# A change to a kernel

A Trainium2 kernel in Tile for eight cores. Each change is traced through the code before it is run; then its result is given, and at the end why.

## The inputs

From the reference program:

~~~python
D_MODEL = 1024
BATCH = 1
SEQ = 512
DEPTH = 2
N_EVEN = (DEPTH + 1) // 2
N_ODD = DEPTH // 2
EPS = 1e-6
N_MOD = 6
ATTN_WIDTH = D_MODEL // 2
HEAD_DIM = 64
N_HEADS = ATTN_WIDTH // HEAD_DIM
Q_PER_KV = 4
N_KV_HEADS = N_HEADS // Q_PER_KV
KV_WIDTH = N_KV_HEADS * HEAD_DIM
WINDOW = 128
BLOCK = 128
CONV_WIDTH = D_MODEL - ATTN_WIDTH
CONV_K = 3
IN_WIDTH = ATTN_WIDTH + 2 * KV_WIDTH + 3 * CONV_WIDTH
SPLITS = (ATTN_WIDTH,
          ATTN_WIDTH + KV_WIDTH,
          ATTN_WIDTH + 2 * KV_WIDTH,
          ATTN_WIDTH + 2 * KV_WIDTH + CONV_WIDTH,
          ATTN_WIDTH + 2 * KV_WIDTH + 2 * CONV_WIDTH)
MIX_OUT_WIDTH = ATTN_WIDTH + CONV_WIDTH
POOL_SIZES = (2, 4, 8, 16)
N_POOL_GROUPS = len(POOL_SIZES)
POOL_GROUP = D_MODEL // N_POOL_GROUPS
N_EXPERTS = 16
N_EXPERT_GROUPS = 4
EXPERTS_PER_GROUP = N_EXPERTS // N_EXPERT_GROUPS
TOP_K = 2
EXPERT_FF = 256
kernel_name = "hybrid_swa_conv_pool_grouped_moe_adaln"
_drawn_inputs = setup_float32
def setup_float32(seed: int = 0) -> dict:
    key = jax.random.key(0)
    ks = jax.random.split(key, 20)
    f32 = jnp.float32
    nrm = lambda k, shape, sc: jax.random.normal(k, shape, f32) * sc
    return {
        "x": nrm(ks[0], (BATCH, SEQ, D_MODEL), 1.0),
        "c": nrm(ks[1], (BATCH, D_MODEL), 1.0),
        "w_ada": nrm(ks[2], (DEPTH, D_MODEL, N_MOD * D_MODEL), 0.5 * D_MODEL ** -0.5),
        "b_ada": nrm(ks[3], (DEPTH, N_MOD * D_MODEL), 0.02),
        "norm_mix": 1.0 + nrm(ks[4], (DEPTH, D_MODEL), 0.05),
        "norm_ffn": 1.0 + nrm(ks[5], (DEPTH, D_MODEL), 0.05),
        "w_in": nrm(ks[6], (N_EVEN, D_MODEL, IN_WIDTH), D_MODEL ** -0.5),
        "w_out": nrm(ks[7], (N_EVEN, MIX_OUT_WIDTH, D_MODEL), MIX_OUT_WIDTH ** -0.5),
        "sinks": nrm(ks[8], (N_EVEN, N_HEADS), 0.5),
        "conv_w": nrm(ks[9], (N_EVEN, CONV_K, CONV_WIDTH), CONV_K ** -0.5),
        "w_pool": nrm(ks[10], (N_ODD, N_POOL_GROUPS, POOL_GROUP, POOL_GROUP), POOL_GROUP ** -0.5),
        "pool_scale": 1.0 + nrm(ks[11], (N_ODD, D_MODEL), 0.1),
        "w_router": nrm(ks[12], (D_MODEL, N_EXPERTS), D_MODEL ** -0.5),
        "b_router": nrm(ks[13], (N_EXPERTS,), 0.01),
        "w_gate": nrm(ks[14], (DEPTH, N_EXPERTS, D_MODEL, EXPERT_FF), D_MODEL ** -0.5),
        "w_up": nrm(ks[15], (DEPTH, N_EXPERTS, D_MODEL, EXPERT_FF), D_MODEL ** -0.5),
        "w_down": nrm(ks[16], (DEPTH, N_EXPERTS, EXPERT_FF, D_MODEL), EXPERT_FF ** -0.5),
        "norm_final": 1.0 + nrm(ks[17], (D_MODEL,), 0.05),
    }
def setup_float32(seed=0):
    import zlib
    import numpy as np
    out = dict(_drawn_inputs(seed))
    spreads = {}
    factors = {'sinks': 3.131}
    for name, (base, spread) in spreads.items():
        noise = np.random.default_rng([zlib.crc32(name.encode()), seed]).standard_normal(out[name].shape)
        drawn = base * np.exp(spread * noise) if base else spread * noise
        out[name] = __import__('jax').numpy.asarray(drawn.astype(out[name].dtype))
    for name, factor in factors.items():
        out[name] = (out[name] * factor).astype(out[name].dtype)
    return out
def setup_inputs():
    return {k: jnp.asarray(v).astype(jnp.bfloat16) for k, v in setup_float32(0).items()}
~~~

## The kernel

This version passes the check below. Parts that the changes do not touch are left out, as marked.

~~~python
from contextlib import ExitStack
import ml_dtypes
import numpy as np
import concourse.bass as bass
from concourse import mybir
BF = mybir.dt.bfloat16
F32 = mybir.dt.float32
I32 = mybir.dt.int32
U32 = mybir.dt.uint32
ALU = mybir.AluOpType
ACTF = mybir.ActivationFunctionType
X = mybir.AxisListType.X
GROUPS = [list(range(8))]
ALL8 = ("core_a", "core_b", "hbm")
EPS = 1e-6
NEG = -1.0e30
CAP = 32
ROUNDS = (0, 32)
FORCE = 0
SHARED = {"wada0": "s_wada", "wada1": "s_wada", "x": "s_x", "ysend": "s_x", "uT": "s_ut", "htok": "s_ut", "ht2": "s_ut",
          "hid": "s_hid", "junk1": "s_hid", "cu": "s_cu", "xh": "s_cu", "win": "s_win", "sqf": "s_win", "wins": "s_wins", "hn": "s_wins", "junk0": "s_h4", "h4": "s_h4",
          "cgs": "s_cgs", "h2": "s_cgs", "xoT": "s_h3", "h3": "s_h3", "sq": "s_sq", "hb": "s_hb", "gb": "s_gb",
          "fb_00": "s_cgs", "fb_01": "s_h3", "fb_mix": "s_cgs", "fb_10": "s_h4", "fb_11": "s_h3"}
def _order(tc, a, b, sync):
    cls = mybir.DependencyClass.Sync if sync else mybir.DependencyClass.NoSync
    tc.add_manual_dep(a.ins, b.ins.name, mybir.DependencyInfo(cls, mybir.DependencyReason.DATA), reason="order")
class _InOrder:
    def __init__(self, tc, engine):
        self.tc, self.engine, self.last, self.active = tc, engine, None, True
    def __getattr__(self, name):
        call = getattr(self.engine, name)
        def run(*args, **kw):
            inst = call(*args, **kw)
            if self.last is not None and self.active:
                _order(self.tc, inst, self.last, False)
            self.last = inst
            return inst
        return run
def input_shard_spec():
    return {
        "c": (None, ALL8),
        "w_ada": (None, ALL8, None),
        "w_gate": (None, ALL8, None, None),
        "w_up": (None, ALL8, None, None),
        "w_down": (None, ALL8, None, None),
    }
def _tables():
# ... lines 48 to 54 left out
    t["iotap"] = np.tile(slot.reshape(-1), (128, 1))
# ... lines 56 to 58 left out
    t["iotap2"] = np.tile(p2.reshape(-1), (128, 1))
    t["iota4"] = np.tile(np.arange(4), (128, 1))
    t["iota64"] = np.tile(np.arange(4) * 64, (128, 1))
# ... lines 62 to 65 left out
    t["mlt"] = np.tile(mlt.reshape(-1), (128, 1))
# ... lines 67 to 76 left out
def _attn_bias():
    i = np.arange(128)[:, None]
    j = np.arange(256)[None, :]
    dist = i + 128 - j
    ok = (dist >= 0) & (dist < 128)
    out = np.zeros((8, 128, 256), np.float32)
    for h in range(8):
        out[h] = np.where(ok, dist * 2.0 ** (-(h + 1.0)), -NEG)
    return out.reshape(8 * 128, 256)
# ... lines 86 to 101 left out
def kernel(tc, ins, outs):
    nc = tc.nc
    G, SP = nc.gpsimd, nc.sync
    T, V, S = _InOrder(tc, nc.tensor), _InOrder(tc, nc.vector), _InOrder(tc, nc.scalar)
    GO = _InOrder(tc, nc.gpsimd)
    out = outs[0]
    with tc.sbuf_pool(name="sb", bufs=1) as sb, tc.sbuf_pool(name="wk", bufs=2) as wk, \
            tc.psum_pool(name="pb", bufs=5) as pb, tc.psum_pool(name="pm", bufs=3) as pm:
        seen = {}
        def st(shape, dt, name):
            k = seen.get(name, 0)
            seen[name] = k + 1
            return sb.tile(shape, dt, name="%s_%d" % (name, k), tag=SHARED.get(name, "%s@%d" % (name, k)))
        def big(shape, dt=F32):
            return pb.tile(shape, dt, name="big", tag="big")
        def small(shape, dt=F32):
            return pm.tile(shape, dt, name="small", tag="small")
        def after(a, b, sync=True):
            _order(tc, a, b, sync)
        queue = []
        def load(depth=3, gate=None, **kw):
            d = SP.dma_start(**kw)
            if queue:
                after(d, queue[-1], sync=False)
            if depth and len(queue) >= depth:
                after(d, queue[-depth])
            if gate is not None:
                after(d, gate)
            if depth:
                queue.append(d)
            return d
# ... lines 133 to 136 left out
        yrcv = [[st([128, 1024], BF, "yr") for _ in range(2)] for _ in range(2)]
# ... lines 138 to 141 left out
        def open_exchange(landing):
            own = ExitStack()
            exch["cc"] = own.enter_context(tc.collective(replica_groups=GROUPS, shared_outs=[t[:] for t in landing],
                                                         sems=len(landing)))
            exch["sems"] = list(exch["cc"].sems)
            return own
        def send(dst, src, **pattern):
            sem = exch["sems"].pop(0)
            inc = exch["cc"].remote_dma_broadcast_einops(dst, src, remote_sem=sem, **pattern)
            exch["cc"].wait_inc(sem, inc, acquire=[dst])
# ... lines 152 to 157 left out
        S.dma_start(out=c_sb[:], in_=ins["c"][0, :].rearrange("(p o) -> p o", o=1))
        S.dma_start(out=ident_t[:], in_=ctab_d[:, 0:128])
        x_sb = st([128, 4, 1024], BF, "x")
        wada0 = st([128, 6144], BF, "wada0")
        def ldx(i):
            load(20, out=x_sb[:, i, :], in_=ins["x"][0, i * 128:(i + 1) * 128, :])
        def ldada0(i, **kw):
            load(out=wada0[:, i * 1024:(i + 1) * 1024], in_=ins["w_ada"][0, :, i * 1024:(i + 1) * 1024], **kw)
# ... lines 166 to 171 left out
        onesc = onesc_t[:]
# ... lines 173 to 200 left out
        w_in = ins["w_in"][0]
        def ldwin(m, lo, o, gate=None):
            load(20, gate=gate, out=win[:, :, m, lo:lo + 64], in_=w_in[:, bass.ds(o, 64)].rearrange("(k p) c -> p k c", p=128))
        ldwin(0, 0, pid * 64)
# ... lines 205 to 234 left out
        wd = st([128, 2, 2, 2, 1024], BF, "wd")
        def ldup(l, gate=None):
            for k in range(0, 8, 4):
                for e in range(2):
                    load(out=wg[:, l, e, k:k + 4], gate=gate,
                         in_=ins["w_gate"][l, e, k * 128:(k + 4) * 128, :].rearrange("(k p) f -> p k f", p=128))
                    gate = None
                    load(out=wu[:, l, e, k:k + 4], in_=ins["w_up"][l, e, k * 128:(k + 4) * 128, :].rearrange("(k p) f -> p k f", p=128))
        def lddown(l, gate=None):
            for e in range(2):
                for f in range(2):
                    load(out=wd[:, l, e, f], gate=gate, in_=ins["w_down"][l, e, f * 128:(f + 1) * 128, :])
                    gate = None
        def cbs(k, p=128):
            return cb[0:p, off[k][0] - 128:off[k][1] - 128]
        ident = ident_t[:]
        dummy = st([128, 1], F32, "dummy")
        S.activation(out=dummy[:], in_=zer[:, 0:1], func=ACTF.Tanh)
        def warm(n, w=512):
            if not T.active:
                return
            ps = small([128, 512])
            for _ in range(n):
                T.matmul(ps[:, 0:w], lhsT=zer[:, 0:128], rhs=zer[:, 0:w], start=True, stop=True)
        def rsqrt(dst, mean, on_pool=False):
            p = dst.shape[0]
            t = wk.tile([p, 1], F32, name="rs_t")
            (GO if on_pool else V).tensor_scalar(out=t[:], in0=mean, scalar1=EPS, scalar2=None, op0=ALU.add)
            GO.tensor_tensor(out=dst, in0=t[:], in1=mhalf[0:p, :], op=ALU.pow)
        cth = st([128, 1], F32, "cth")
        S.activation(out=cth[:], in_=c_sb[:], func=ACTF.Tanh, scale=0.5)
# ... lines 266 to 277 left out
        def ada_part(k, l, w, c0, c1):
            n = c1 - c0
            ps = small([128, n, 2])
            for i in range(n):
                T.matmul(ps[:, i, :], lhsT=w[:, (c0 + i) * 128:(c0 + i + 1) * 128], rhs=chl[:], start=True, stop=True)
            part = st([128, n], F32, "adap")
            part0_red.append(V.tensor_reduce(out=part[:], in_=ps[:], axis=X, op=ALU.add))
            return part
        def ada_join(k, l, c0, c1):
            msl = mod[:, l * 48 + c0:l * 48 + c1]
            V.tensor_reduce(out=msl, in_=ada_in[k][:].rearrange("p r n -> p n r"), axis=X, op=ALU.add)
            V.tensor_tensor(out=msl, in0=msl, in1=badaT[:, l * 48 + c0:l * 48 + c1], op=ALU.add)
        def md(l, j):
            return mod[:, l * 48 + j * 8:l * 48 + j * 8 + 8]
        def scale_of(l, j, gcol, name):
            t = st([128, 8], F32, name)
            V.scalar_tensor_tensor(out=t[:], in0=md(l, j), scalar=1.0, in1=gam[:, gcol:gcol + 8], op0=ALU.add, op1=ALU.mult)
            return t
# ... lines 296 to 299 left out
        def moments(i):
            q = wk.tile([128, 2], F32, name="half_ss")
# ... lines 302 to 309 left out
            else:
# ... lines 311 to 315 left out
                GO.tensor_tensor(out=ss0[:, i:i + 1], in0=q[:, 0:1], in1=q[:, 1:2], op=ALU.add)
            rsqrt(rstd0[:, i:i + 1], ss0[:, i:i + 1], on_pool=True)
        def xtile(i):
            V.tensor_scalar(out=diag[:, i, :], in0=ident, scalar1=rstd0[:, i:i + 1], scalar2=None, op0=ALU.mult)
            pss = []
            for hf in range(2):
                ps = big([128, 4, 128])
                for k in range(4):
                    dt = hf * 4 + k
                    T.matmul(ps[:, k, :], lhsT=x_sb[:, i, dt * 128:(dt + 1) * 128], rhs=diag[:, i, :], start=True, stop=True)
                pss.append(ps)
            return pss
        def xput(i, pss):
            for hf in range(2):
                o = uT[:, hf * 4:hf * 4 + 4, i * 128:(i + 1) * 128]
                (V.tensor_copy(o, pss[hf][:]) if hf else S.copy(out=o, in_=pss[hf][:]))
        moments(0)
        moments(1)
# ... lines 334 to 340 left out
        xput(1, p1)
        tpa = small([128, 96], BF)
        T.transpose(tpa[:], rowsA[:], ident[0:96, 0:96])
        tpb = small([128, 48], BF)
        T.transpose(tpb[:], rowsB[:], ident[0:48, 0:48])
        warm(3)
        p2 = xtile(2)
        warm(2)
        moments(3)
        S.copy(out=badaT[:], in_=tpa[:])
        S.copy(out=gam[:], in_=tpb[:])
        ada_join(0, 0, 0, 16)
        a1_0 = scale_of(0, 1, 0, "a1_0")
        b1b = st([128, 8], BF, "b1b")
        V.tensor_copy(b1b[:], md(0, 0))
        p3 = xtile(3)
        xput(2, p2)
        wins = st([128, 8, 3, 128], BF, "wins")
        def scale_win(lo, hi):
            for dt in range(8):
                if dt % 2 == 0:
                    V.tensor_scalar(out=wins[:, dt, lo:hi], in0=win[:, dt, lo:hi], scalar1=a1_0[:, dt:dt + 1], scalar2=None, op0=ALU.mult)
                else:
                    S.activation(out=wins[:, dt, lo:hi], in_=win[:, dt, lo:hi], func=ACTF.Copy, scale=a1_0[:, dt:dt + 1])
        scale_win(0, 2)
        xput(3, p3)
        scale_win(2, 3)
        pbp = small([128, 3])
        for m in range(3):
            for dt in range(8):
# ... lines 371 to 405 left out
        def project(hh, m):
            c0, c1 = hh * 256, hh * 256 + 256
            ps = big([128, 256])
            for dt in range(8):
                T.matmul(ps[:], lhsT=wins[:, dt, m, :], rhs=uT[:, dt, c0:c1], start=(dt == 0), stop=(dt == 7))
            if m == 0:
                S.activation(out=qT[:, c0:c1], in_=ps[0:64, :], func=ACTF.Identity, scale=-0.125, bias=nqb[0:64, :])
                S.activation(out=bgs[64:128, c0:c1], in_=ps[64:128, :], func=ACTF.Identity, bias=pbs[64:128, 0:1])
            elif m == 1:
                V.tensor_scalar(out=kT[:, c0:c1], in0=ps[0:64, :], scalar1=pbs[0:64, 1:2], scalar2=None, op0=ALU.add)
                S.activation(out=cgs[64:128, c0:c1], in_=ps[64:128, :], func=ACTF.Identity, bias=pbs[64:128, 1:2])
            else:
                S.activation(out=vT[:, c0:c1], in_=ps[0:64, :], func=ACTF.Identity, bias=pbs[0:64, 2:3])
            return ps
        def conv_in(hh, ps):
            c0, c1 = hh * 256, hh * 256 + 256
            V.scalar_tensor_tensor(out=cu[64:128, 2 + c0:2 + c1], in0=ps[64:128, :], scalar=pbs[64:128, 2:3],
                                   in1=cgs[64:128, c0:c1], op0=ALU.add, op1=ALU.mult)
        def conv_out(hh):
            c0, c1 = hh * 256, hh * 256 + 256
            ps = big([128, 256])
            for k in range(3):
                T.matmul(ps[:], lhsT=diagc[:, k, :], rhs=cu[:, c0 + k:c1 + k], start=(k == 0), stop=(k == 2))
            return ps
        def gate_conv(hh, ps):
            c0, c1 = hh * 256, hh * 256 + 256
            V.tensor_tensor(out=catT[64:128, c0:c1], in0=ps[64:128, :], in1=bgs[64:128, c0:c1], op=ALU.mult)
        prob = {}
        def scores(b):
            k0 = 0 if b else 128
            ps = big([128, 256])
            T.matmul(ps[:, k0:], lhsT=qT[:, b * 128:(b + 1) * 128], rhs=kT[:, (b - 1) * 128 + k0:(b + 1) * 128],
                     start=True, stop=True)
            s = scb[b % 2]
            V.tensor_tensor_reduce(out=s[:, k0:256], in0=ps[:, k0:], in1=abias[:, k0:], scale=1.0, scalar=nsink[:, 0:1],
                                   op0=ALU.add, op1=ALU.min, accum_out=nmx[:, b:b + 1])
            p = st([128, 257], BF, "prob")
            S.activation(out=p[:, k0:], in_=s[:, k0:], func=ACTF.Exp, scale=-1.0, bias=nmx[:, b:b + 1],
                         accum_out=sm[:, b:b + 1])
            prob[b] = p
        def values(hh):
            sl = slice(2 * hh, 2 * hh + 2)
            psv = small([128, 2, 64], BF)
            for i, b in enumerate((2 * hh, 2 * hh + 1)):
                T.transpose(psv[:, i, :], vT[:, b * 128:(b + 1) * 128], ident[0:64, 0:64])
            S.copy(out=vtok[:, sl, :], in_=psv[:])
        def normalise(b):
            k0 = 0 if b else 128
            V.reciprocal(out=rden[:, b:b + 1], in_=sm[:, b:b + 1])
            pn = st([128, 256], BF, "pn")
            V.tensor_scalar(out=pn[:, k0:], in0=prob[b][:, k0:256], scalar1=rden[:, b:b + 1], scalar2=None, op0=ALU.mult)
            prob[b] = pn
        def weigh_in(hh):
            for b in (2 * hh, 2 * hh + 1):
                k0 = 0 if b else 128
                pn = prob[b]
                pt = small([128, 256], BF)
                if b:
                    T.transpose(pt[:, 0:128], pn[:, 0:128], ident)
                T.transpose(pt[:, 128:256], pn[:, 128:256], ident)
                pT = wk.tile([128, 256], BF, name="pT")
                (V.tensor_copy(pT[:, k0:], pt[:, k0:]) if b % 2 else S.copy(out=pT[:, k0:], in_=pt[:, k0:]))
                prob[b] = pT
        def weigh_out(hh):
            pss = []
            for b in (2 * hh, 2 * hh + 1):
                pT = prob[b]
                ov = small([64, 128])
                if b:
                    T.matmul(ov[:], lhsT=vtok[:, b - 1, :], rhs=pT[:, 0:128], start=True, stop=False)
                T.matmul(ov[:], lhsT=vtok[:, b, :], rhs=pT[:, 128:256], start=(b == 0), stop=True)
                pss.append(ov)
            return pss
        def gather(hh, pss):
            for i, b in enumerate((2 * hh, 2 * hh + 1)):
                S.copy(out=catT[0:64, b * 128:(b + 1) * 128], in_=pss[i][:])
        project(0, 0)
        project(0, 1)
        xa = project(0, 2)
        scores(0)
        scores(1)
        normalise(0)
        conv_in(0, xa)
        normalise(1)
        project(1, 0)
        project(1, 1)
        weigh_in(0)
        values(0)
        scores(2)
        scores(3)
        xb = project(1, 2)
        normalise(2)
        normalise(3)
        conv_in(1, xb)
        c0 = conv_out(0)
        w0 = weigh_out(0)
        values(1)
        weigh_in(1)
        gate_conv(0, c0)
        gather(0, w0)
        c1 = conv_out(1)
        w1 = weigh_out(1)
        gate_conv(1, c1)
        gather(1, w1)
        part1 = ada_part(1, 0, wada0, 16, 48)
        send(cat[:], catT[:].rearrange("p (s t) -> p s t", s=8), rearrange="R p S f -> S p R f")
        send(ada_in[1][:], part1[:], repeat="R p f -> S p R f")
        def moe_consts(l):
            a2 = scale_of(l, 4, 16 + 8 * l, "a2")
            w = st([128, 8, 16], F32, "wrp")
            GO.tensor_tensor(out=w[:], in0=wr_f[:], in1=a2[:].unsqueeze(2).to_broadcast([128, 8, 16]), op=ALU.mult)
            mc[l] = [a2, w, None]
        def moe_bias_in(l):
            b2 = st([128, 8, 2], BF, "b2hl")
            V.tensor_copy(b2[:, :, 0], md(l, 3))
            V.tensor_tensor(out=b2[:, :, 1], in0=md(l, 3), in1=b2[:, :, 0], op=ALU.subtract)
            mc[l][2] = b2
        def moe_bias(l):
            b2 = mc[l][2]
            ps = small([64, 16])
            for dt in range(8):
                for j in range(2):
                    T.matmul(ps[:], lhsT=b2[:, dt, j:j + 1].to_broadcast([128, 64]), rhs=wr_b[:, dt, :],
                             start=(dt == 0 and j == 0), stop=(dt == 7 and j == 1))
            mc[l][2] = ps
        def moe_bias_out(l):
            k = st([64, 16], F32, "cst")
            V.tensor_copy(k[:], mc[l][2][:])
            mc[l][2] = k
        mc = {}
        xoT = st([128, 8, 64], F32, "xoT")
        for hf in range(2):
            ps = small([128, 4, 64], BF)
            for k in range(4):
                dt = hf * 4 + k
                T.transpose(ps[:, k, :], xo[:, dt * 128:(dt + 1) * 128], ident[0:64, 0:64])
            S.copy(out=xoT[:, hf * 4:hf * 4 + 4, :], in_=ps[:])
        warm(1)
        ada_join(1, 0, 16, 48)
        moe_consts(0)
        moe_bias_in(0)
        def square(h, sq, hf, cast):
            hs = h[:, hf * 4:hf * 4 + 4, :]
            S.activation(out=sq[:, hf * 4:hf * 4 + 4], in_=hs if cast else hs.unsqueeze(2).to_broadcast([128, 4, 2, 64]),
                         func=ACTF.Square, scale=1.0 / 32)
        def residual(ps2, base, gcol, name, cast=True, both=False):
            h = st([128, 8, 64], F32, name)
            sq = None if cast is None else st([128, 8, 64] if cast else [128, 8, 2, 64], BF, "sq" if cast else "sqf")
            hb = st([128, 8, 64], BF, "hb") if cast else None
            for hf in range(2):
                t = wk.tile([128, 4, 64], F32, name="res_t")
                if both and hf:
                    for k in range(4):
                        S.activation(out=t[:, k, :], in_=ps2[hf][:, k, :], func=ACTF.Copy, scale=gcol[:, 4 + k:5 + k])
                else:
                    V.tensor_tensor(out=t[:], in0=ps2[hf][:], in1=gcol[:, hf * 4:hf * 4 + 4].unsqueeze(2).to_broadcast([128, 4, 64]), op=ALU.mult)
                V.tensor_tensor(out=h[:, hf * 4:hf * 4 + 4, :], in0=t[:], in1=base[:, hf * 4:hf * 4 + 4, :], op=ALU.add)
                if sq is not None:
                    square(h, sq, hf, cast)
            if cast:
                for hf in range(2):
                    S.copy(out=hb[:, hf * 4:hf * 4 + 4, :], in_=h[:, hf * 4:hf * 4 + 4, :])
            return h, sq, hb
        def token_rstd(sq, name):
            ps = small([64, 1])
            for dt in range(8):
                T.matmul(ps[:], lhsT=sq[:, dt, :], rhs=onesc, start=(dt == 0), stop=(dt == 7))
            r = st([64, 1], F32, name + "r")
            rsqrt(r[:], ps[:])
            return r
        def to_tokens(hb):
            pair = []
            for hf in range(2):
                ps = small([64, 4, 128], BF)
                for k in range(4):
                    T.transpose(ps[:, k, :], hb[:, hf * 4 + k, :], ident)
                pair.append(ps)
            return pair
        def moe(l, h, sq, hb, mid=None, tail=None, n_warm=0, base=None):
            a2, wrp, cst = mc[l]
            raw = small([64, 16])
            msq = small([64, 1])
            def logit(dt):
                T.matmul(raw[:], lhsT=h[:, dt, :], rhs=wrp[:, dt, :], start=(dt == 0), stop=(dt == 7))
            def power(dt):
                T.matmul(msq[:], lhsT=sq[:, dt, :], rhs=onesc, start=(dt == 0), stop=(dt == 7))
            warm(5, 128)
            for dt in range(4):
                logit(dt)
            for dt in range(4):
                power(dt)
            logit(4)
            for dt in range(4, 8):
                power(dt)
            logit(5)
            logit(6)
            logit(7)
            rstd = st([64, 1], F32, "rstd")
            if T.active:
                moe_bias_out(l)
                cst = mc[l][2]
            rsqrt(rstd[:], msq[:])
            lg = st([64, 16], F32, "lg")
            V.scalar_tensor_tensor(out=lg[:], in0=raw[:], scalar=rstd[:, 0:1], in1=cst[:], op0=ALU.mult, op1=ALU.add)
            th = st([64, 16], F32, "th")
            th_i = S.activation(out=th[:], in_=lg[:], func=ACTF.Tanh, scale=0.5)
            htok = st([64, 1024], BF, "htok")
            pst = to_tokens(hb)
            S.copy(out=htok[:, 0:512], in_=pst[0][:].rearrange("p a b -> p (a b)"))
            S.copy(out=htok[:, 512:1024], in_=pst[1][:].rearrange("p a b -> p (a b)"))
            warm(14, 128)
            bi = st([64, 16], F32, "bi")
            V.scalar_tensor_tensor(out=bi[:], in0=th[:], scalar=0.5, in1=br_h[:], op0=ALU.mult, op1=ALU.add)
            b3 = bi[:].rearrange("p (g j) -> p g j", g=4)
            bi_i = b3.unsqueeze(2).to_broadcast([64, 4, 4, 4])
            bi_j = b3.unsqueeze(3).to_broadcast([64, 4, 4, 4])
            pair = st([64, 4, 16], F32, "pair")
            V.tensor_tensor(out=pair[:].rearrange("p g (j i) -> p g j i", j=4), in0=bi_i, in1=bi_j, op=ALU.add)
            gs8 = gs8s[l]
            offd = pair[:, :, 1:16].rearrange("p g (a b) -> p g a b", a=3)[:, :, :, 0:4]
# ... lines 626 to 630 left out
            oh = st([64, 4], BF, "oh")
            V.tensor_tensor(out=oh[:], in0=cbs("iota4", 64), in1=ix8[:, 0:1].to_broadcast([64, 4]), op=ALU.is_equal)
            cum = small([64, 4])
            T.matmul(cum[:], lhsT=cbs("ones", 1), rhs=cbs("iota64", 1), start=True, stop=False)
            T.matmul(cum[:], lhsT=cbs("upper", 64), rhs=oh[:], start=False, stop=True)
            slot = st([64, 1], F32, "slot")
            sj = st([64, 4], F32, "sj")
            V.tensor_tensor_reduce(out=sj[:], in0=cum[:], in1=oh[:], scale=1.0, scalar=0.0, op0=ALU.mult, op1=ALU.add,
                                   accum_out=slot[:])
            if base is not None:
                V.tensor_scalar(out=slot[:], in0=slot[:], scalar1=-1.0 * base, scalar2=None, op0=ALU.add)
            Pr = st([64, 128], BF, "Pr")
            V.tensor_scalar(out=Pr[:], in0=cbs("iotap", 64), scalar1=slot[:, 0:1], scalar2=rstd[:, 0:1],
                            op0=ALU.is_equal, op1=ALU.mult)
            warm(5, 128)
            mine = []
            xss = []
            for q in range(4):
                xs = big([128, 2, 128])
                for k in range(2):
                    dt = q * 2 + k
                    T.matmul(xs[:, k, :], lhsT=htok[:, dt * 128:(dt + 1) * 128], rhs=Pr[:], start=True, stop=True)
                xss.append(xs)
            for hf in range(2):
                py = wk.tile([128, 8, 4, CAP], BF, name="pay")
                for k in (0, 2, 1, 3):
                    dt = hf * 4 + k
                    o = py[:, :, k, :].rearrange("p (g h) s -> p g h s", g=4)
                    i_ = xss[dt // 2][:, k % 2, :].rearrange("p (g s) -> p g s", g=4).unsqueeze(2).to_broadcast([128, 4, 2, 32])
                    if k < 2:
                        last = V.tensor_scalar(out=o, in0=i_, scalar1=a2[:, dt:dt + 1], scalar2=md(l, 3)[:, dt:dt + 1],
                                               op0=ALU.mult, op1=ALU.add)
                        mine.append(last)
                    else:
                        act = S.activation(out=o, in_=i_, func=ACTF.Identity, scale=a2[:, dt:dt + 1],
                                           bias=md(l, 3)[:, dt:dt + 1])
                        for v in mine[-2:]:
                            tc.declare_no_dep(act.ins, v.ins, reason="other columns of the payload")
# ... lines 669 to 675 left out
            P = st([64, 128], BF, "P")
# ... lines 677 to 688 left out
            V.tensor_tensor(out=gsg[:], in0=gsel[:].rearrange("p (g j) -> p g j", g=4),
                            in1=oh[:].unsqueeze(2).to_broadcast([64, 4, 4]), op=ALU.mult)
            g4 = st([64, 4], F32, "g4")
            V.tensor_reduce(out=g4[:], in_=gsg[:].rearrange("p g j -> p j g"), axis=X, op=ALU.add)
# ... lines 693 to 697 left out
            V.tensor_scalar(out=g4b[:], in0=g4[:], scalar1=grd[:, 0:1], scalar2=None, op0=ALU.mult)
            warm(n_warm, 128)
            hps = [big([128, 2, 256]) for _ in range(4)]
            def up(hf, ef):
                e, f = ef // 2, ef % 2
                for q, w in enumerate((wg, wu)):
                    for k in range(4):
                        dt = hf * 4 + k
                        mm = T.matmul(hps[ef][:, q, :], lhsT=w[:, l, e, dt, f * 128:(f + 1) * 128], rhs=rcv[l][hf][:, :, k, :],
                                      start=(dt == 0 and q == 0), stop=(dt == 7 and q == 1))
                return mm
            start = up(0, 0)
            up(0, 1)
            gp = small([2, 2, 128])
            for hh in range(2):
                T.matmul(gp[:, hh, :], lhsT=g4b[:, 2 * hh:2 * hh + 2], rhs=P[:], start=True, stop=True)
            load_ = small([4, 1])
            T.matmul(load_[:], lhsT=oh[:], rhs=onesc[0:64], start=True, stop=True)
            pt2 = small([128, 2, 64], BF)
            for b in range(2):
                T.transpose(pt2[:, b, :], P2[:, b], ident[0:64, 0:64])
            gpay = gpays[l]
            V.tensor_copy(gpay[0:2, :, 0:CAP].rearrange("p (g h) s -> p h g s", g=4), gp[:].rearrange("p h (g s) -> p h g s", g=4))
            V.tensor_scalar(out=gpay[0:4, :, CAP:CAP + 1], in0=load_[:].unsqueeze(1).to_broadcast([4, 8, 1]), scalar1=CAP + 0.5, scalar2=None,
                            op0=ALU.is_gt)
            PT = st([128, 2, 64], BF, "PT")
            S.copy(out=PT[:], in_=pt2[:])
            send(grcv[l][:], gpay[:], rearrange="R p S f -> S p R f")
            if mid:
                mid(start)
            up(0, 2)
            up(0, 3)
            up(1, 0)
            gbp = small([128, 2, 256])
            for j in range(2):
                T.matmul(gbp[:, j, :], lhsT=cbs("esel", 2)[:, j * 128:(j + 1) * 128], rhs=grcv[l][0:2, :, 0:CAP], start=True, stop=True)
            gb = st([128, 2, 256], BF, "gb")
            S.copy(out=gb[:], in_=gbp[:])
            hid = st([128, 4, 2, 8, 16], BF, "hid")
            for ef in range(4):
# ... lines 738 to 740 left out
                tg = wk.tile([128, 256], F32, name="tg")
                S.activation(out=tg[:], in_=ps[:, 0, :], func=ACTF.Tanh, scale=0.5)
                bb = wk.tile([128, 256], BF, name="bb")
                V.tensor_tensor(out=bb[:], in0=ps[:, 1, :], in1=gb[:, ef // 2, :], op=ALU.mult)
                aa = wk.tile([128, 256], BF, name="aa")
                V.scalar_tensor_tensor(out=aa[:], in0=tg[:], scalar=1.0, in1=ps[:, 0, :], op0=ALU.add, op1=ALU.mult)
                V.tensor_tensor(out=hid[:, ef].rearrange("p b r s -> p r b s"),
                                in0=aa[:].rearrange("p (r b s) -> p r b s", r=8, b=2),
                                in1=bb[:].rearrange("p (r b s) -> p r b s", r=8, b=2), op=ALU.mult)
            ysend = st([128, 2, 1024], BF, "ysend")
            for b in range(2):
                yps = [big([128, 512]) for _ in range(2)]
                for efs in ((0, 1, 2), (3,)):
                    for n in range(2):
                        for ef in efs:
                            T.matmul(yps[n][:], lhsT=hid[:, ef, b].rearrange("p r s -> p (r s)"),
                                     rhs=wd[:, l, ef // 2, ef % 2, n * 512:(n + 1) * 512], start=(ef == 0), stop=(ef == 3))
                S.copy(out=ysend[:, b, 512:1024], in_=yps[1][:])
                V.tensor_copy(ysend[:, b, 0:512], yps[0][:])
                send(yrcv[l][b][:], ysend[:, b, :], rearrange="R (S s) f -> S (R s) f")
            if tail:
                tail()
            res = []
            for hf in range(2):
                ps = big([128, 4, 64])
                for k in range(4):
                    dt = hf * 4 + k
                    for b in range(2):
                        T.matmul(ps[:, k, :], lhsT=yrcv[l][b][:, dt * 128:(dt + 1) * 128], rhs=PT[:, b, :],
                                 start=(b == 0), stop=(b == 1))
                res.append(ps)
            return res
        mixps = []
        first = None
        for hf in range(2):
            ps = big([128, 4, 64])
            for k in range(4):
                dt = hf * 4 + k
                for r in range(8):
                    mm = T.matmul(ps[:, k, :], lhsT=wout[:, r, dt * 128:(dt + 1) * 128], rhs=cat[:, r, :],
                                  start=(r == 0), stop=(r == 7))
                    first = first or mm
            mixps.append(ps)
        moe_bias(0)
        ldup(0, first)
        wada1 = st([128, 6144], BF, "wada1")
        wpool = st([128, 8, 256], BF, "wpool")
        pool_d = nc.inline_tensor(_pool_tables(), name="ptab")
        ptab = st([128, 2, 4, 64], BF, "ptab")
        def later_loads(gate):
            lddown(0, gate)
            for i in range(6):
                load(out=wada1[:, i * 1024:(i + 1) * 1024], in_=ins["w_ada"][1, :, i * 1024:(i + 1) * 1024])
            for i in range(2):
                load(out=wpool[:, i * 4:i * 4 + 4], in_=ins["w_pool"][0, i * 2:i * 2 + 2].rearrange("g (c p) e -> p (g c) e", p=128))
            load(0, out=ptab[:].rearrange("p a g t -> p (a g t)"), in_=pool_d[bass.ds(pid * 128, 128), :])
            ldup(1)
            lddown(1)
        def layer1_ada():
            part = ada_part(2, 1, wada1, 0, 48)
            send(ada_in[2][:], part[:], repeat="R p f -> S p R f")
        h1, sq1, hb1 = residual(mixps, xoT, md(0, 2), "h1")
        h2, sq2, hb2 = residual(moe(0, h1, sq1, hb1, mid=later_loads, tail=layer1_ada, n_warm=22), h1, md(0, 5), "h2", both=True)
        psg = st([128, 8], F32, "psg")
        a1_1_t = []
        def pool_mix(sq2, hb2):
            rs1 = token_rstd(sq2, "p1")
            pst2 = to_tokens(hb2)
            xh = st([64, 1024], BF, "xh")
            pv = [p[:].rearrange("p a b -> p (a b)") for p in pst2]
            ht2 = st([64, 1024], BF, "ht2")
            V.tensor_scalar(out=xh[32:64, 0:512], in0=pv[0][32:64], scalar1=rs1[32:64, 0:1], scalar2=None, op0=ALU.mult)
            S.activation(out=xh[32:64, 512:1024], in_=pv[1][32:64], func=ACTF.Copy, scale=rs1[32:64, 0:1])
            V.tensor_copy(ht2[:, 0:512], pv[0])
            S.copy(out=ht2[:, 512:1024], in_=pv[1])
            warm(10, 128)
            send(xhalo[:], xh[48:64, :], repeat="R p f -> S (R p) f")
            Mr = st([64, 256], BF, "Mr")
            V.tensor_scalar(out=Mr[:], in0=ptab[0:64, 0].rearrange("p g t -> p (g t)"), scalar1=rs1[:, 0:1], scalar2=None, op0=ALU.mult)
            pooled = st([128, 8, 64], BF, "pooled")
            pps = [big([128, 4, 64]) for _ in range(2)]
            for dt in range(8):
                g = dt // 2
                T.matmul(pps[dt // 4][:, dt % 4, :], lhsT=ht2[:, dt * 128:(dt + 1) * 128], rhs=Mr[:, g * 64:(g + 1) * 64],
                         start=(dt % 4 == 0), stop=False)
            if T.active:
                ada_join(2, 1, 0, 48)
                a1_1_t.append(scale_of(1, 1, 8, "a1_1"))
                V.tensor_tensor(out=psg[:], in0=gam[:, 40:48], in1=md(1, 2), op=ALU.mult)
                moe_consts(1)
                moe_bias_in(1)
            a1_1 = a1_1_t[0]
            for dt in range(8):
                g = dt // 2
                T.matmul(pps[dt // 4][:, dt % 4, :], lhsT=xhalo[:, dt * 128:(dt + 1) * 128], rhs=ptab[:, 1, g, :], start=False,
                         stop=(dt % 4 == 3))
            for hf in range(2):
                V.tensor_tensor(out=pooled[:, hf * 4:hf * 4 + 4, :], in0=pps[hf][:],
                                in1=a1_1[:, hf * 4:hf * 4 + 4].unsqueeze(2).to_broadcast([128, 4, 64]), op=ALU.mult)
            plps = []
            for hf in range(2):
                ps = big([128, 4, 64])
                for k in range(4):
                    dt = hf * 4 + k
                    g = dt // 2
                    for cc_ in range(2):
                        T.matmul(ps[:, k, :], lhsT=wpool[:, 2 * g + cc_, (dt % 2) * 128:(dt % 2 + 1) * 128], rhs=pooled[:, 2 * g + cc_, :],
                                 start=(cc_ == 0), stop=(cc_ == 1))
                plps.append(ps)
            if T.active:
                moe_bias(1)
            return plps
        h3, sq3, hb3 = residual(pool_mix(sq2, hb2), h2, psg, "h3")
        h4, sq4, hb4 = residual(moe(1, h3, sq3, hb3, n_warm=22), h3, md(1, 5), "h4", cast=False, both=True)
        def finish(h4, sq4):
            hn = st([128, 4, 2, 64], F32, "hn")
            for q in range(2):
                V.tensor_tensor(out=hn[:, q * 2:q * 2 + 2].rearrange("p k c t -> p c k t"),
                                in0=h4[:].rearrange("p (c k) t -> p c k t", c=2)[:, :, q * 2:q * 2 + 2],
                                in1=gam[:, 32:40].rearrange("p (c k) -> p c k", c=2)[:, :, q * 2:q * 2 + 2].unsqueeze(3).to_broadcast([128, 2, 2, 64]),
                                op=ALU.mult)
            rps = small([128, 1])
            for dt in range(8):
                T.matmul(rps[:], lhsT=sq4[:, dt].rearrange("p c t -> p (c t)"), rhs=onesc, start=(dt == 0), stop=(dt == 7))
            rsf = st([128, 1], F32, "rsf")
            rsqrt(rsf[:], rps[:])
            tps = []
            for q in range(2):
                ps = big([128, 2, 128])
                for k in range(2):
                    T.transpose(ps[:, k, :], hn[:, q * 2 + k].rearrange("p c t -> p (c t)"), identf[:])
                tps.append(ps)
            for q in range(2):
                ps = tps[q]
                o = st([128, 256], BF, "otk")
                i_ = ps[:].rearrange("p a b -> p (a b)")
                if q == 0:
                    V.tensor_scalar(out=o[:], in0=i_, scalar1=rsf[:, 0:1], scalar2=None, op0=ALU.mult)
                else:
                    S.activation(out=o[:], in_=i_, func=ACTF.Copy, scale=rsf[:, 0:1])
                send(oall[q][:], o[:], repeat="R p f -> S p R f")
            for q in range(2):
                for c in range(2):
                    (SP if c else S).dma_start(
                        out=out[0][:, c * 512 + q * 256:c * 512 + q * 256 + 256].rearrange("(r p) f -> p r f", r=8),
                        in_=oall[q][c * 64:(c + 1) * 64])
        finish(h4, sq4)
        fps = small([1, 8])
        for l in range(2):
            T.matmul(fps[:], lhsT=onesc[0:4], rhs=grcv[l][0:4, :, CAP], start=(l == 0), stop=(l == 1))
        fsum = st([1, 1], F32, "fsum")
        V.tensor_reduce(out=fsum[:], in_=fps[:], axis=X, op=ALU.add)
# ... lines 893 to 896 left out
        for eng in (T, V, S, GO):
            eng.active = False
        seen.clear()
        with tc.If(full > FORCE):
            h, sq, hb = h1, None, None
            for l in range(2):
                if l == 1:
                    with open_exchange([xhalo]):
                        plps = pool_mix(sq, hb)
                        h, sq, hb = residual(plps, h, psg, "fb_mix")
                else:
                    sq = st([128, 8, 64], BF, "sq")
                    hb = st([128, 8, 64], BF, "hb")
                    for hf in range(2):
                        square(h, sq, hf, True)
                        S.copy(out=hb[:, hf * 4:hf * 4 + 4, :], in_=h[:, hf * 4:hf * 4 + 4, :])
                acc = h
                for rd, base in enumerate(ROUNDS):
                    with open_exchange([rcv[l][0], rcv[l][1], grcv[l], yrcv[l][0], yrcv[l][1]]):
                        seen.clear()
                        ps2 = moe(l, h, sq, hb, base=base)
                        last_round = rd == len(ROUNDS) - 1
                        nm = "fb_%d%d" % (l, rd)
                        if last_round and l == 1:
                            acc, sqn, hbn = residual(ps2, acc, md(l, 5), nm, cast=False)
                        elif last_round:
                            acc, sqn, hbn = residual(ps2, acc, md(l, 5), nm)
                        else:
                            acc, _, _ = residual(ps2, acc, md(l, 5), nm, cast=None)
                h, sq, hb = acc, sqn, hbn
            seen.clear()
            with open_exchange(oall):
                finish(h, sq)
~~~

## The check

Each version is built for the chip and then run in the instruction-level simulator with its race detector on. The run must end, and the outputs must be finite and agree with the reference within bounds. A version can fail by a data race, a semaphore race, a deadlock, NaN or inf, wrong values, a read of memory that it has not written, or a refusal by the build. The simulator fills memory that was never written with NaN and refuses most reads of bytes that still belong to an earlier tile. Tile gives a tile its slot at its first write; tiles of one tag take their slots in the order in which the code first writes them, while other ready work may be reordered; a deadlock over slots is found when the kernel is built.

## Change 1, to the kernel above

~~~diff
--- before.py
+++ after.py
@@ -497,12 +497,11 @@
         normalise(2)
         normalise(3)
         conv_in(1, xb)
+        gather(0, weigh_out(0))
+        values(1)
         c0 = conv_out(0)
-        w0 = weigh_out(0)
-        values(1)
         weigh_in(1)
         gate_conv(0, c0)
-        gather(0, w0)
         c1 = conv_out(1)
         w1 = weigh_out(1)
         gate_conv(1, c1)
@@ -522,7 +521,7 @@
             mc[l][2] = b2
         def moe_bias(l):
             b2 = mc[l][2]
-            ps = small([64, 16])
+            ps = big([64, 16])
             for dt in range(8):
                 for j in range(2):
                     T.matmul(ps[:], lhsT=b2[:, dt, j:j + 1].to_broadcast([128, 64]), rhs=wr_b[:, dt, :],
@@ -546,18 +545,18 @@
         moe_bias_in(0)
         def square(h, sq, hf, cast):
             hs = h[:, hf * 4:hf * 4 + 4, :]
-            S.activation(out=sq[:, hf * 4:hf * 4 + 4], in_=hs if cast else hs.unsqueeze(2).to_broadcast([128, 4, 2, 64]),
-                         func=ACTF.Square, scale=1.0 / 32)
+            S.activation(out=sq[:, hf * 4:hf * 4 + 4], in_=hs, func=ACTF.Square, scale=1.0 / 32)
         def residual(ps2, base, gcol, name, cast=True, both=False):
             h = st([128, 8, 64], F32, name)
-            sq = None if cast is None else st([128, 8, 64] if cast else [128, 8, 2, 64], BF, "sq" if cast else "sqf")
+            sq = None if cast is None else st([128, 8, 64], BF, "sq" if cast else "sqf")
             hb = st([128, 8, 64], BF, "hb") if cast else None
+            t1 = wk.tile([128, 4, 64], F32, name="res_t")
+            if both:
+                for k in range(4):
+                    S.activation(out=t1[:, k, :], in_=ps2[1][:, k, :], func=ACTF.Copy, scale=gcol[:, 4 + k:5 + k])
             for hf in range(2):
-                t = wk.tile([128, 4, 64], F32, name="res_t")
-                if both and hf:
-                    for k in range(4):
-                        S.activation(out=t[:, k, :], in_=ps2[hf][:, k, :], func=ACTF.Copy, scale=gcol[:, 4 + k:5 + k])
-                else:
+                t = t1 if hf else wk.tile([128, 4, 64], F32, name="res_t")
+                if not (both and hf):
                     V.tensor_tensor(out=t[:], in0=ps2[hf][:], in1=gcol[:, hf * 4:hf * 4 + 4].unsqueeze(2).to_broadcast([128, 4, 64]), op=ALU.mult)
                 V.tensor_tensor(out=h[:, hf * 4:hf * 4 + 4, :], in0=t[:], in1=base[:, hf * 4:hf * 4 + 4, :], op=ALU.add)
                 if sq is not None:
@@ -567,6 +566,7 @@
                     S.copy(out=hb[:, hf * 4:hf * 4 + 4, :], in_=h[:, hf * 4:hf * 4 + 4, :])
             return h, sq, hb
         def token_rstd(sq, name):
+            warm(3)
             ps = small([64, 1])
             for dt in range(8):
                 T.matmul(ps[:], lhsT=sq[:, dt, :], rhs=onesc, start=(dt == 0), stop=(dt == 7))
@@ -581,7 +581,7 @@
                     T.transpose(ps[:, k, :], hb[:, hf * 4 + k, :], ident)
                 pair.append(ps)
             return pair
-        def moe(l, h, sq, hb, mid=None, tail=None, n_warm=0, base=None):
+        def moe(l, h, sq, hb, mid=None, tail=None, n_warm=0, base=None, end=None):
             a2, wrp, cst = mc[l]
             raw = small([64, 16])
             msq = small([64, 1])
@@ -589,7 +589,7 @@
                 T.matmul(raw[:], lhsT=h[:, dt, :], rhs=wrp[:, dt, :], start=(dt == 0), stop=(dt == 7))
             def power(dt):
                 T.matmul(msq[:], lhsT=sq[:, dt, :], rhs=onesc, start=(dt == 0), stop=(dt == 7))
-            warm(5, 128)
+            warm(2)
             for dt in range(4):
                 logit(dt)
             for dt in range(4):
@@ -602,9 +602,11 @@
             logit(7)
             rstd = st([64, 1], F32, "rstd")
             if T.active:
+                moe_bias(l)
+            rsqrt(rstd[:], msq[:])
+            if T.active:
                 moe_bias_out(l)
                 cst = mc[l][2]
-            rsqrt(rstd[:], msq[:])
             lg = st([64, 16], F32, "lg")
             V.scalar_tensor_tensor(out=lg[:], in0=raw[:], scalar=rstd[:, 0:1], in1=cst[:], op0=ALU.mult, op1=ALU.add)
             th = st([64, 16], F32, "th")
@@ -760,15 +762,18 @@
                 send(yrcv[l][b][:], ysend[:, b, :], rearrange="R (S s) f -> S (R s) f")
             if tail:
                 tail()
+            warm(3)
             res = []
             for hf in range(2):
                 ps = big([128, 4, 64])
                 for k in range(4):
                     dt = hf * 4 + k
                     for b in range(2):
-                        T.matmul(ps[:, k, :], lhsT=yrcv[l][b][:, dt * 128:(dt + 1) * 128], rhs=PT[:, b, :],
+                        mm = T.matmul(ps[:, k, :], lhsT=yrcv[l][b][:, dt * 128:(dt + 1) * 128], rhs=PT[:, b, :],
                                  start=(b == 0), stop=(b == 1))
                 res.append(ps)
+            if end:
+                end(mm)
             return res
         mixps = []
         first = None
@@ -781,7 +786,6 @@
                                   start=(r == 0), stop=(r == 7))
                     first = first or mm
             mixps.append(ps)
-        moe_bias(0)
         ldup(0, first)
         wada1 = st([128, 6144], BF, "wada1")
         wpool = st([128, 8, 256], BF, "wpool")
@@ -794,13 +798,14 @@
             for i in range(2):
                 load(out=wpool[:, i * 4:i * 4 + 4], in_=ins["w_pool"][0, i * 2:i * 2 + 2].rearrange("g (c p) e -> p (g c) e", p=128))
             load(0, out=ptab[:].rearrange("p a g t -> p (a g t)"), in_=pool_d[bass.ds(pid * 128, 128), :])
-            ldup(1)
-            lddown(1)
         def layer1_ada():
             part = ada_part(2, 1, wada1, 0, 48)
             send(ada_in[2][:], part[:], repeat="R p f -> S p R f")
         h1, sq1, hb1 = residual(mixps, xoT, md(0, 2), "h1")
-        h2, sq2, hb2 = residual(moe(0, h1, sq1, hb1, mid=later_loads, tail=layer1_ada, n_warm=22), h1, md(0, 5), "h2", both=True)
+        def last_loads(gate):
+            ldup(1, gate)
+            lddown(1)
+        h2, sq2, hb2 = residual(moe(0, h1, sq1, hb1, mid=later_loads, tail=layer1_ada, n_warm=22, end=last_loads), h1, md(0, 5), "h2", both=True)
         psg = st([128, 8], F32, "psg")
         a1_1_t = []
         def pool_mix(sq2, hb2):
@@ -825,6 +830,7 @@
                          start=(dt % 4 == 0), stop=False)
             if T.active:
                 ada_join(2, 1, 0, 48)
+                warm(2)
                 a1_1_t.append(scale_of(1, 1, 8, "a1_1"))
                 V.tensor_tensor(out=psg[:], in0=gam[:, 40:48], in1=md(1, 2), op=ALU.mult)
                 moe_consts(1)
@@ -847,8 +853,6 @@
                         T.matmul(ps[:, k, :], lhsT=wpool[:, 2 * g + cc_, (dt % 2) * 128:(dt % 2 + 1) * 128], rhs=pooled[:, 2 * g + cc_, :],
                                  start=(cc_ == 0), stop=(cc_ == 1))
                 plps.append(ps)
-            if T.active:
-                moe_bias(1)
             return plps
         h3, sq3, hb3 = residual(pool_mix(sq2, hb2), h2, psg, "h3")
         h4, sq4, hb4 = residual(moe(1, h3, sq3, hb3, n_warm=22), h3, md(1, 5), "h4", cast=False, both=True)
@@ -861,7 +865,7 @@
                                 op=ALU.mult)
             rps = small([128, 1])
             for dt in range(8):
-                T.matmul(rps[:], lhsT=sq4[:, dt].rearrange("p c t -> p (c t)"), rhs=onesc, start=(dt == 0), stop=(dt == 7))
+                T.matmul(rps[:], lhsT=sq4[:, dt].unsqueeze(1).to_broadcast([128, 2, 64]), rhs=onesc, start=(dt == 0), stop=(dt == 7))
             rsf = st([128, 1], F32, "rsf")
             rsqrt(rsf[:], rps[:])
             tps = []
~~~

### Trace

1. Hunks in order.
 - (a) Attention: `gather(0, weigh_out(0))` and `values(1)` move ahead of `conv_out(0)` (tag small, `catT`, `vtok`).
 - (b) `moe_bias` takes its PSUM tile from big instead of small.
 - (c) `square`/`residual`: `sqf` shrinks from [128,8,2,64] to [128,8,64]; `t1` is made before the loop, and with `both` is filled first.
 - (d) `token_rstd` gains `warm(3)`; `moe` gains `end`, and its first warm becomes `warm(2)`.
 - (e) `moe_bias(l)` is called inside `moe` after `logit(7)`, `moe_bias_out` after `rsqrt`; the two old calls go.
 - (f) `warm(3)` before the result matmuls, `mm` kept, `end(mm)`.
 - (g) `ldup(1)`, `lddown(1)` move from `later_loads` to `last_loads(gate)`.
 - (h) `warm(2)` in `pool_mix`.
 - (i) `finish`: `lhsT=sq4[:, dt].unsqueeze(1).to_broadcast([128, 2, 64])`.

2. Hunk (a), slots of small (3). On T: `weigh_in(0)` writes pt(0), pt(1); `values(0)` writes psv; after `project(1, 2)`, `weigh_out(0)` first-writes ov(0), ov(1). Can ov(0) get a slot? It needs pt(0) drained by `S.copy(out=pT[:, k0:]...)`, which precedes it in the S chain. pt(1) is drained by V, psv by S, both emitted earlier. Then the two gather copies free ov(0), ov(1) before S reaches the `vtok` copy of `values(1)`. `weigh_in(1)` then needs pt(2), pt(3), with slots freed by earlier instructions. Every release sits earlier in its engine's chain than anything depending on it, so no cycle forms.

3. Hunk (a), data. ov(0) is block 0, with `start=(b == 0), stop=True`. ov(1) reads `vtok[:, 0]` and `vtok[:, 1]`, both written by `values(0)`. `values(1)` writes `vtok[:, 2:4]`; its source `vT[:, 256:512]` comes from `project(1, 2)`, which is earlier. The pT buffers (2) of blocks 0 and 1 are released by `weigh_out(0)`, ahead of blocks 2 and 3. `gather(0)` writes `catT[0:64, 0:256]`, while `gate_conv` writes partitions 64-127. `conv_out(0)` reads `cu` columns 0 to 257; `conv_in` still comes first. The move keeps all values.

4. Hunks (b) and (e): is `mc[l][2]` of the right kind at each use? For l=0: `moe_consts(0)` puts None, `moe_bias_in(0)` puts b2, then `moe` unpacks `cst` = b2. `moe_bias(0)` replaces it with the PSUM tile, `moe_bias_out` with SBUF k, and `cst = mc[l][2]` takes k before `lg` reads it. For l=1, `moe_bias_in(1)` runs inside `pool_mix`, before `moe(1, ...)`. In the If, `T.active` is False, so neither call runs and `cst` is k from the main pass. `lg` reads `raw` from PSUM and `cst` from SBUF, so V has one PSUM tensor input.

5. Tag big (5) around `moe_bias`. At l=0 mixps hold two; `residual` drains both before h1 is complete, and `logit` reads h1. The bias tile takes another; V frees it with `V.tensor_copy(k[:], mc[l][2][:])`. On V before that copy is the add of `rsqrt`, which waits for `msq`, finished before the bias matmuls on T. Four `xs` tiles follow: 4+1=5. At l=1 the two `plps` play the part of mixps. On small, a tenant has gone: warm, raw, msq make three, and the warm tile has no reader. `pst` needs raw or msq back; `lg` and `rsqrt` read them. T is not asked for anything later in its own chain.

6. Accumulation in the bias bank: `start=(dt == 0 and j == 0)`, then 15 additions to [64,16]. The Trainium skill's PSUM page says a first matmul clears the whole bank's bits on its quadrants; this tile owns its bank, so no other group is cut.

7. Hunk (c), `res_t` (2 buffers). With `both=False`: hf=0 makes t and V writes it; hf=1 uses t1, first written there. With `both=True`: S writes t1 for k=0..3 from `ps2[1]`, scale columns 4..7, then V writes t from `ps2[0]`. Does the early S work block V? S waits for `res[1]` on T; V's hf=0 multiply and add read `ps2[0]`, `gcol` and the base, and their t takes its slot after t1, which S writes first; `square(hf=0)` follows on S after t1; V's hf=1 add reads t1, complete by then. Slots come from the previous residual, whose adds are earlier on V. No loop. The `if not (both and hf)` test leaves t1 unwritten by V only where S filled it, columns 0 to 3 all covered.

8. `square` now writes `sq[:, hf*4:hf*4+4]`, shape [128,4,64], from `hs` of the same shape, for both casts. `cast=None` skips it. Readers of `sqf`: only `finish`, main and fallback, both through the new lhsT.

9. Hunks (d), (f), (h): the warm tile is [128,512] fp32 = 2048 bytes, one bank, as in the earlier `warm(3)`; nobody reads it. In `pool_mix` it falls between the two halves of the `pps` sums. Could it clear their bits? It is in tag small, another bank. The slot: `pst2`'s two tiles are read by the `xh` and `ht2` instructions, emitted earlier, and the tile of `token_rstd` by `rsqrt`. Before `res`, the gp, load_, pt2, gbp and ada tiles all have earlier readers.

10. Hunk (g): is `wg[:, 1]` written before `moe(1)` reads it? `end(mm)` runs inside `moe(0)`, so those DMAs precede `up` of layer 1 in code. The gate makes the first DMA wait for the last result matmul, which waits for `yrcv`. Does that matmul need anything later on SP? Its inputs are yrcv and PT, not loads behind the gate; `wada1`, `wpool` and `ptab` were issued in `later_loads`, ahead. `up` binds its own `mm`, so the gate is the one from the result loop. The fallback leaves `end=None`. No cycle; just later weights.

11. Hunk (i), values. The lhsT pattern is [row,128],[0,2],[1,64]: column c*64+t holds sq of token t, so `rps` row (c t) sums token t over dt 0..7, matching `hn`'s "p c t -> p (c t)". `rps` has 128 rows, all written.

12. Hunk (i), legality. Is a three-dimension stationary operand accepted? Stationary operands elsewhere are two-dimensional; a step of 0 occurs in `b2[...].to_broadcast([128, 64])`, and three dimensions occur only for rhs, as `rcv[l][hf][:, :, k, :]`. The SBUF page gives an operand one start address and step/count pairs, up to four dimensions, with partitions from dim 0 alone; this pattern fits. The tensor-engine page gives fast weight load a condition on column step; whether two strided dims bother that path the Trainium skill does not say. No printed line refuses it, and none proves the builder accepts it: the one open risk.

13. Weighing. Slots, order, bits, names and the fallback path close. The riskiest new access is the broadcast stationary read of `sq4` in `finish`, closed for contents by the `S.activation(out=sq[:, hf * 4:hf * 4 + 4], in_=hs, ...)` line and for encoding by the pattern's three dims. The forecast is a pass, with a build refusal there as the leading alternative.

Verdict before the run: it passes the check (chance of passing: 77 in 100).

### Result

The version was refused by the build.

~~~text
AssertionError: matmul: the stationary operand (lhsT) lowers to [[512, 128], [0, 2], [1, 64]], which must be a [K, M] pattern with exactly one free dimension (got 3 dims including the partition dim); slice or rearrange lhsT so its free dims merge (the compiler back end: "RHS AP can only have one free dimension")
~~~

## Trying a fix

Step 12 named this access and left it open. In the message, [512, 128] is the partition dim of `sq4` (8 times 64 elements per row), [0, 2] the broadcast and [1, 64] the tokens. A step of 0 beside a step of 1 cannot merge into the one free dimension that `lhsT` may have.

~~~diff
--- before.py
+++ after.py
@@ -865,6 +865,7 @@
                                 op=ALU.mult)
             rps = small([128, 1])
-            for dt in range(8):
-                T.matmul(rps[:], lhsT=sq4[:, dt].unsqueeze(1).to_broadcast([128, 2, 64]), rhs=onesc, start=(dt == 0), stop=(dt == 7))
+            for c in range(2):
+                for dt in range(8):
+                    T.matmul(rps[c * 64:(c + 1) * 64], lhsT=sq4[:, dt, :], rhs=onesc, start=(dt == 0), stop=(dt == 7))
             rsf = st([128, 1], F32, "rsf")
             rsqrt(rsf[:], rps[:])
~~~

Each `lhsT` is now [128, 64] with one free dimension, and `sq4` keeps its halved size. The two groups fill rows 0-63 and 64-127 of `rps` one after the other, so no clearing of bits can cut an open sum, and all 128 rows are written before `rsqrt`. The new risk is an output that starts at partition 64, which no printed matmul has. Faults behind the refusal may also show. A pass is likelier. Chance of passing: 86 in 100.

The patched version passed the check.

The pass confirms that the refused pattern was the fault and that outputs starting at partitions 0 and 64 are accepted; it was not run on a chip. The patch cures the fault and keeps the halved `sq4`. It gives up the single matmul per `dt`, with 16 in place of 8. Storing the duplicate in `square` again would also mend it, but takes back that part. No hunk was tested alone.

## Why change 1 failed

The rule that decides the case comes from the build's message: a stationary operand has exactly one free dimension. Two free dims that each count more than one element merge only if the outer step equals the inner extent times the inner step. The SBUF page's operand layout of several step and count pairs is the more general form, and the stationary operand gets less of it here.

Before the change a stored duplicate, [128, 8, 2, 64], protected these lines: `rearrange("p c t -> p (c t)")` merged its two contiguous runs into one of 128.

On a chip. The build refuses this version, so no program exists and nothing reaches a chip.

The trace in hindsight. Step 11 wrote the exact pattern, and step 12 asked whether it is accepted as a stationary operand, then found no objection: "this pattern fits" and "No printed line refuses it". It took the general operand layout as the stationary operand's rule, and left only the builder's acceptance as an open risk. Step 13 turned the absence of a refusal into a closure "for encoding by the pattern's three dims", although step 12 had left acceptance open.

The printed code pointed the other way. The old line flattened with `"p c t -> p (c t)"`, and `hid[:, ef, b].rearrange("p r s -> p (r s)")` does the same for another stationary operand, while moving operands such as `rcv[l][hf][:, :, k, :]` stay three-dimensional. The broadcast `b2[:, dt, j:j + 1].to_broadcast([128, 64])` has only one free dim, so it was no precedent. The tensor-engine page speaks of one column step for the weights. Whether the two free dims merge was never computed.

The other steps concern slots, order, accumulation bits and values. The refused build tested none of them. The patched version keeps those hunks and passed, which agrees with the conclusions of steps 2 to 10 for the hunks taken together.

To carry over. When a matmul's `lhsT` becomes a broadcast or strided view, compute its step and count pairs and check that the free dims merge into one. A pattern that is legal as a moving operand is no evidence for the stationary one.
